# A change to a kernel

A Trainium2 kernel in Tile for eight cores. Each change is traced through the code before it is run; then its result is given, and at the end why.

## The inputs

From the reference program:

~~~python
D_MODEL = 1024
BATCH = 1
SEQ = 512
DEPTH = 2
GRID_W = 64
CTX_LEN = 256
D_MIX = D_MODEL
N_GROUPS_MIX = 4
GROUP_W = D_MIX // N_GROUPS_MIX
D_FF = 4 * D_MODEL
NORM_EPS = 1e-6
GN_EPS = 1e-5
CONV_K = 31
CONV_NORM_GROUPS = 4
RW_HEAD = 64
RW_HEADS = GROUP_W // RW_HEAD
RW_DECAY_LORA = 64
RW_A_LORA = 64
RW_GATE_LORA = 128
RW_LNX_EPS = 64e-5
POOL_WINDOWS = (2, 4, 8, 16)
POOL_CH = GROUP_W // len(POOL_WINDOWS)
MLA_HEADS = 4
MLA_NOPE = 64
MLA_ROPE = 32
MLA_V = 64
MLA_Q_RANK = 256
MLA_KV_RANK = 128
ROPE_BASE = 10000.0
Q_BLOCK = 128
N_CONV_IN = 2 * GROUP_W
N_POOL_IN = GROUP_W
N_Q_IN = MLA_Q_RANK
N_RW_IN = 3 * GROUP_W + RW_GATE_LORA + 2 * RW_DECAY_LORA + 2 * RW_A_LORA
N_KV_IN = MLA_KV_RANK + MLA_ROPE
OFF_POOL = N_CONV_IN
OFF_Q = OFF_POOL + N_POOL_IN
OFF_RW = OFF_Q + N_Q_IN
OFF_KV = OFF_RW + N_RW_IN
P_IN = OFF_KV + N_KV_IN
RW_R = 0
RW_K = GROUP_W
RW_V = 2 * GROUP_W
RW_G = 3 * GROUP_W
RW_W = RW_G + RW_GATE_LORA
RW_A = RW_W + 2 * RW_DECAY_LORA
~~~

The reference program's inputs, by name, type and shape, before any split over the cores:

~~~text
x: bfloat16 [1, 512, 1024]
c: bfloat16 [1, 1024]
ctx: bfloat16 [1, 256, 1024]
c_ctx: bfloat16 [1024]
ada_w: bfloat16 [2, 1024, 6144]
ada_b: bfloat16 [2, 6144]
norm1_g: bfloat16 [2, 1024]
norm2_g: bfloat16 [2, 1024]
w_in: bfloat16 [2, 1024, 2336]
w_out: bfloat16 [2, 1024, 1024]
conv_dw: bfloat16 [2, 31, 256]
conv_db: bfloat16 [2, 256]
conv_gn_g: bfloat16 [2, 256]
conv_gn_b: bfloat16 [2, 256]
conv_pw: bfloat16 [2, 256, 256]
pool_w: bfloat16 [2, 4, 64, 64]
pool_scale: bfloat16 [2, 256]
rw_mu_prev: bfloat16 [2, 1152]
rw_mu_next: bfloat16 [2, 1152]
rw_w0: bfloat16 [2, 2, 256]
rw_w2: bfloat16 [2, 2, 64, 256]
rw_a0: bfloat16 [2, 2, 256]
rw_a2: bfloat16 [2, 2, 64, 256]
rw_g2: bfloat16 [2, 128, 256]
rw_kk: bfloat16 [2, 256]
rw_ka: bfloat16 [2, 256]
rw_rk: bfloat16 [2, 4, 64]
rw_lnx_g: bfloat16 [2, 256]
rw_lnx_b: bfloat16 [2, 256]
mla_qn_g: bfloat16 [2, 256]
mla_wuq: bfloat16 [2, 256, 384]
mla_kvn_g: bfloat16 [2, 128]
mla_wukv: bfloat16 [2, 128, 512]
mlp_w1: bfloat16 [2, 1024, 4096]
mlp_w2: bfloat16 [2, 4096, 1024]
final_g: bfloat16 [1024]
~~~

## The kernel

This version passes the check below. Parts that the changes do not touch are left out, as marked.

~~~python
import contextlib
import numpy as np
import ml_dtypes
import concourse.bass as bass
from concourse import mybir
F = mybir.ActivationFunctionType
A = mybir.AluOpType
AX = mybir.AxisListType
BF = mybir.dt.bfloat16
F32 = mybir.dt.float32
G8 = [list(range(8))]
ALL8 = ("core_a", "core_b", "hbm")
HD = ("core_a", "core_b")
CDEC = 0.5 * float(np.exp(-0.5))
def input_shard_spec():
    return {
        "x": (None, ALL8, None),
        "ctx": (None, ALL8, None),
        "ada_w": (None, None, ALL8),
        "ada_b": (None, ALL8),
        "mlp_w1": (None, None, ALL8),
        "mlp_w2": (None, ALL8, None),
# ... lines 23 to 30 left out
def host_tables():
# ... lines 32 to 35 left out
    for c in range(8):
# ... lines 37 to 55 left out
        for g, w in enumerate((2, 4, 8, 16)):
            for n, base, off in ((512, 64 * c, 0), (256, 32 * c, 64)):
                tt = base + np.arange(64 if n == 512 else 32)
                lo = np.clip(tt - w // 2, 0, n)
                hi = np.clip(tt + w - w // 2, 0, n)
# ... lines 61 to 64 left out
    return cb.astype(ml_dtypes.bfloat16), cf
def bc(ap, axis, n):
    a = ap.unsqueeze(axis)
    shp = list(a.shape)
    shp[axis] = n
    return a.broadcast_to(shp)
def kernel(tc, ins, outs):
    nc = tc.nc
    V, S, P, T, DQ = nc.vector, nc.scalar, nc.gpsimd, nc.tensor, nc.sync
# ... lines 74 to 79 left out
    QS = [slice(0, 64), slice(64, 128)]
    MAN = {mybir.EngineType.PE, mybir.EngineType.DVE, mybir.EngineType.Activation, mybir.EngineType.Pool}
    MAN2 = {mybir.EngineType.PE, mybir.EngineType.DVE, mybir.EngineType.Activation}
    SYNC = mybir.DependencyInfo(mybir.DependencyClass.Sync, mybir.DependencyReason.DATA)
    hd64 = (pid // 2) * 64
    d64 = (pid % 2) * 64
    with tc.sbuf_pool(name="sb", bufs=1) as sb, tc.psum_pool(name="pA", bufs=4) as pA, \
            tc.psum_pool(name="pB", bufs=2) as pB, tc.psum_pool(name="pC", bufs=2) as pC:
        def st(name, shape, dt=BF, tag=None):
            return sb.tile(list(shape), dt, name=name, tag=tag or name)
        def pa(dt=F32):
            return pA.tile([128, 512 if dt == F32 else 1024], dt, tag="a", name="psa")
        def pb(dt=F32):
            return pB.tile([128, 512 if dt == F32 else 1024], dt, tag="b", name="psb")
        def pc(dt=F32):
            return pC.tile([128, 512 if dt == F32 else 1024], dt, tag="c", name="psc")
        def mm(out, lhsT, rhs, start=True, stop=True):
            return T.matmul(out, lhsT, rhs, start=start, stop=stop, skip_group_check=True)
        def tr(out, in_, ident):
            return T.transpose(out, in_, ident)
        def act(out, in_, f, **k):
            return S.activation(out, in_, f, **k)
        def tt(out, a, b, op, eng=None):
            return (eng or V).tensor_tensor(out=out, in0=a, in1=b, op=op)
        def ts(out, a, s1, s2, op0, op1=A.bypass, eng=None):
            return (eng or V).tensor_scalar(out, a, s1, s2, op0, op1)
        def stt(out, a, s, b, op0, op1):
            return V.scalar_tensor_tensor(out=out, in0=a, scalar=s, in1=b, op0=op0, op1=op1)
        def exchange(pairs):
            with tc.collective(replica_groups=G8, shared_outs=[o for o, _, _ in pairs], sems=1) as cc:
                (recv,) = cc.sems
                inc = 0
                for o, i, k in pairs:
                    inc += cc.remote_dma_broadcast_einops(o, i, remote_sem=recv, **k)
                cc.wait_inc(recv, inc, acquire=[o for o, _, _ in pairs])
# ... lines 115 to 120 left out
        RA = st("prowA", [32, 2, 128])
# ... lines 122 to 134 left out
        P.dma_start(out=cb[:], in_=cb_d[bass.ds(pid, 1)].rearrange("a p f -> (a p) f"))
        cf = st("cf", [128, 259], F32)
        P.dma_start(out=cf[:], in_=cf_d[bass.ds(pid, 1)].rearrange("a p f -> (a p) f"))
        TRI = cb[:, 0:128]
# ... lines 139 to 162 left out
        base = st("base", [128, 12, 128])
        V.tensor_copy(base[0:64, :, 64:128], bc(I2[0:64], 1, 12))
        pb3 = st("pb3", [128, 3, 771])
        P.memset(pb3[:, :, 0:1], 0.0)
# ... lines 167 to 187 left out
        SEG = ((0, 0, 64), (1, 64, 96))
        def load_params():
            R = st("prow", [85, 2, 128])
            Rm = st("prow_mu", [4, 1152], tag="Wt")
            Rh = st("prow_hd", [8, 64])
            P.dma_start(out=Rm[0:2, :], in_=ins["rw_mu_prev"][:, :])
            P.dma_start(out=Rm[2:4, :], in_=ins["rw_mu_next"][:, :])
            for j, ap in enumerate((ins["rw_kk"][:, :], ins["rw_ka"][:, :], ins["rw_a0"][:, 0], ins["rw_rk"][:, 0])):
                P.dma_start(out=Rh[2 * j:2 * j + 2, :], in_=ap)
            S.dma_start(out=R[0:62], in_=ins["conv_dw"][:].rearrange("l j (a p) -> (j a) l p", p=128))
            for r, nm in ((70, "mla_qn_g"), (72, "mla_kvn_g"), (62, "conv_db"), (64, "conv_gn_g"), (66, "conv_gn_b"), (68, "pool_scale"),
                          (73, "rw_lnx_g"), (75, "rw_lnx_b")):
                S.dma_start(out=R[r:r + (1 if nm == "mla_kvn_g" else 2)], in_=r128(ins[nm]))
            S.dma_start(out=R[77:85], in_=bc(ins["final_g"][:].rearrange("(k p) -> k p", p=128), 1, 2))
            SW = {}
            SW["w2d"] = st("w2d", [128, 2, 64])
            SW["a2d"] = st("a2d", [128, 2, 64])
            for h in range(2):
                P.dma_start(out=SW["w2d"][64 * h:64 * h + 64], in_=ins["rw_w2"][:, 0].rearrange("l p c -> p l c"))
                P.dma_start(out=SW["a2d"][64 * h:64 * h + 64], in_=ins["rw_a2"][:, 0].rearrange("l p c -> p l c"))
            SW["w0"] = st("w0", [1, 2, 64])
            P.dma_start(out=SW["w0"][:], in_=ins["rw_w0"][:, 0].unsqueeze(0))
            SW["poolw"] = st("poolw", [128, 2, 2, 128])
            V.memset(SW["poolw"][:], 0.0)
            pm = pb()
            Rg = st("prow_g", [4, 6, 64])
            for j, off in enumerate((d64 + 896, d64 + 1024, hd64, hd64 + 256, hd64 + 512, hd64 + 512)):
                V.tensor_copy(Rg[:, j, :], Rm[0:4, bass.ds(off, 64)])
            for g in range(3):
                mm(pm[:, 4 * g:4 * g + 4], Rg[:, 2 * g:2 * g + 2, :].rearrange("p a c -> p (a c)"), ident[0:4, 0:4])
            mm(pm[:, 12:16], Rm[0:4, 768:896], ident[0:4, 0:4])
            for q in QS:
                mm(pm[q, 16:24], Rh[:], ident[0:8, 0:8])
            parM = st("parM", [128, 24], F32)
            V.tensor_copy(parM[:], pm[:, 0:24])
            p = pb(BF)
            for l in range(2):
                tr(p[:, 96 * l:96 * l + 85], R[:, l, :], ident[0:85, 0:85])
            par = st("par", [128, 2, 85], F32)
            V.tensor_copy(par[:], p[:, 0:192].rearrange("p (l c) -> p l c", l=2)[:, :, 0:85])
            return par, parM, SW
        def load_poolw():
            for g in range(4):
                o = 64 * (g % 2)
                DQ.dma_start(out=SW["poolw"][o:o + 64, :, g // 2, o:o + 64], in_=ins["pool_w"][:, g].rearrange("l p c -> p l c"))
        def conv_diags(l, eng):
            cvd = st("cvd", [128, 62, 64])
            for j in range(0, 62, 16):
                n = min(16, 62 - j)
                tt(cvd[:, j:j + n, :], bc(I2, 1, n), bc(pars[:, l, j:j + n], 2, 64), A.mult, eng=eng)
            return cvd
        def load_in(l, dep=None):
            W = {}
            wi = ins["w_in"][l].rearrange("(k p) c -> p k c", p=128)
            W["rwg"] = st("w_rwg", [128, 8, 1152])
            for k in range(0, 8, 2):
                later(dep, W["rwg"][:, k:k + 2, :], wi[:, k:k + 2, 1024:2176])
            W["qkv"] = st("w_qkv", [128, 8, 416])
            later(dep, W["qkv"][:, :, 0:256], wi[:, :, 768:1024])
            later(dep, W["qkv"][:, :, 256:416], wi[:, :, 2176:2336])
            for nm in ("w2d", "a2d", "w0", "poolw"):
                W[nm] = SW[nm][:, l]
            return W
        def load_cp(l, W):
            wi = ins["w_in"][l].rearrange("(k p) c -> p k c", p=128)
            W["cp"] = st("w_cp", [128, 8, 768], tag="big2")
            for k in range(0, 8, 4):
                DQ.dma_start(out=W["cp"][:, k:k + 4, :], in_=wi[:, k:k + 4, 0:768])
        def later(dep, out, in_):
            d = DQ.dma_start(out=out, in_=in_)
            if dep is not None:
                tc.add_manual_dep(d.ins, dep.ins.name, SYNC, reason="weights behind the exchange")
        def load_mix(l, W, dep):
            W["wukv"] = st("wukv", [128, 512])
            later(dep, W["wukv"][:], ins["mla_wukv"][l])
            W["wuq"] = st("wuq", [128, 2, 384])
            later(dep, W["wuq"][:], ins["mla_wuq"][l].rearrange("(k p) c -> p k c", p=128))
            W["g2"] = st("g2", [128, 256])
            later(dep, W["g2"][:], ins["rw_g2"][l])
            W["pw"] = st("pw", [128, 2, 256])
            later(dep, W["pw"][:], ins["conv_pw"][l].rearrange("(k p) c -> p k c", p=128))
        def load_out(l, W, dep):
            W["out"] = st("w_out", [128, 8, 1024])
            wo = ins["w_out"][l].rearrange("(k p) c -> p k c", p=128)
            for k in range(0, 8, 2):
                later(dep, W["out"][:, k:k + 2, :], wo[:, k:k + 2, :])
        def load_mlp(l, W, dep):
            W["w1"] = st("w1", [128, 8, 512])
            w1 = ins["mlp_w1"][l].rearrange("(k p) c -> p k c", p=128)
            W["w2"] = st("w2", [128, 4, 1024])
            w2 = ins["mlp_w2"][l].rearrange("(k p) c -> p k c", p=128)
            for k in range(2):
                later(dep, W["w1"][:, 4 * k:4 * k + 4, :], w1[:, 4 * k:4 * k + 4, :])
            for k in range(2):
                later(dep, W["w2"][:, 2 * k:2 * k + 2, :], w2[:, 2 * k:2 * k + 2, :])
        def ada(l):
            if l == 0:
                aw = aw0
            else:
                aw = aw1["t"]
            p = pb()
            for m in range(6):
                for k in range(8):
                    mm(p[:, 4 * m:4 * m + 4], aw[:, k, 128 * m:128 * m + 128], svec[:, :, k], start=(k == 0), stop=(k == 7))
            mine = st("mod_mine", [128, 6, 2], F32)
            pv = p[:, 0:24].rearrange("p (m s) -> p m s", s=4)
            tt(mine[:], pv[:, :, 0:2], bc(parA[:, l, 16:22], 2, 2), A.add)
            tt(mine[:], mine[:], pv[:, :, 2:4], A.add)
            mod = st(f"mod{l}", [128, 8, 6, 2], F32)
            exchange([(mod[:], mine[:], dict(repeat="R p m s -> S p R m s"))])
            m6 = mod[:].rearrange("p r m s -> p (r m) s").rearrange("p (j k) s -> p j k s", k=8)
            gm = st(f"gm{l}", [128, 2, 8, 2], F32)
            for i, (j, r) in enumerate(((1, 0), (4, 8))):
                stt(gm[:, i], m6[:, j], 1.0, bc(parA[:, l, r:r + 8], 2, 2), A.add, A.mult)
            return m6, gm
        def rms_rep(n, pool=pa):
            sq = st("sq", [128, 8, 96])
            act(sq[:, :, 0:n], x[:, :, 0:n], F.Square)
            p = pool()
            for k in range(8):
                mm(p[0:n, 0:1], sq[:, k, 0:n], ones_c[:], start=(k == 0), stop=(k == 7))
            v = st("rv", [96, 1], F32)
            ts(v[0:n], p[0:n, 0:1], 1.0 / 1024, 1e-6, A.mult, A.add)
            r = st("rr", [96, 1], F32)
            tt(r[0:n], v[0:n], mhalf[0:n, 0:1], A.pow, eng=P)
            dg = st("dg", [96, 96], F32)
            ts(dg[0:n, 0:n], identf[0:n, 0:n], r[0:n], None, A.mult)
            p2 = pool()
            mm(p2[:, 0:n], ones_f[0:n, :], dg[0:n, 0:n])
            return p2
        def norm_mod(dst, pieces, gmi, m6, jb, n, done, lo=None):
            segs = [sg for sg in SEG if sg[1] < n]
            engs = {0: V, 1: P}
            xg = st("xg", [128, 8, 96], F32, tag="YB")
            for s, a, b in segs:
                tt(xg[:, :, a:b], x[:, :, a:b], bc(gmi[:, :, s], 2, b - a), A.mult, eng=engs[s])
            R = rms_rep(n)
            for i, pc in enumerate(pieces):
                for s, a, b in pc:
                    tt(xg[:, :, a:b], xg[:, :, a:b], bc(R[:, a:b], 1, 8), A.mult)
                for s, a, b in pc:
                    o_ = tt(dst(a, b), xg[:, :, a:b], bc(m6[:, jb, :, s], 2, b - a), A.add, eng=engs[s])
                    if s == 0:
                        last = o_
                done(i)
            if lo is not None:
                for s, a, b in segs:
                    e = engs[1 - s]
                    tt(xg[:, :, a:b], xg[:, :, a:b], bc(m6[:, jb, :, s], 2, b - a), A.add, eng=e)
                    tt(lo[:, :, a:b], xg[:, :, a:b], dst(a, b), A.subtract, eng=e)
            return last
        def resid(po, m0, nm, a0, pc, m6, jg):
            tmp = st("rtmp", [128, 8, 64], F32, tag="hid")
            for s, a, b in pc:
                t = tmp[:, 0:nm, 0:b - a]
                xs = x[:, m0:m0 + nm, a:b]
                tt(t, po[:, :, a - a0:b - a0], bc(m6[:, jg, m0:m0 + nm, s], 2, b - a), A.mult)
                last = tt(xs, xs, t, A.add)
            return last
        def layer(l, W, m6, gm, hooks):
            NT = 96 if l == 0 else 64
            HT = NT // 2
            par = pars[:, l]
            muc = lambda g, j: parM[:, 4 * g + 2 * j + l:4 * g + 2 * j + l + 1]
            hdc = lambda j: parM[:, 16 + 2 * j + l:17 + 2 * j + l]
            NB = 3 if l == 0 else 2
            h = st("h", [128, 8, 96])
            hlo = st("hlo", [128, 8, 96], tag="Z1")
            hlast = norm_mod(lambda a, b: h[:, :, a:b], [SEG], gm[:, 0], m6, 0, 96, lambda i: None, hlo)
            hooks["normed"](hlast)
            wr = W["rwg"]
            wrk = wr[:, :, 0:512].rearrange("p k (a h c) -> p k h a c", a=2, h=4)
            wwa = wr[:, :, 896:1152].rearrange("p k (a d c) -> p k d a c", a=2, d=2)
            def fm(ps, j, w):
                for k in range(8):
                    wk = w(k)
                    if len(wk.shape) == 2:
                        mm(ps[:, 96 * j:96 * j + 96], wk, h[:, k, :], start=(k == 0), stop=(k == 7))
                    else:
                        for a in range(2):
                            mm(ps[64 * a:64 * a + 64, 96 * j:96 * j + 96], wk[:, a], h[:, k, :], start=(k == 0), stop=(k == 7))
            src = st("srcW", [128, 3, 8, 96], tag="hid")
            sv = src[:].rearrange("p m (h d) t -> p h d m t", d=2)
            own = st("own5", [128, 5, 96])
            with tc.manual_schedule(engines=MAN):
# ... lines 373 to 377 left out
                t3 = lambda p, a, b: p[:, 96 * a:96 * b].rearrange("p (a t) -> p a t", t=96)
                S.copy(sv[:, :, :, 0, :], bc(t3(p1, 0, 2), 1, 4))
                V.tensor_copy(sv[:, 0:3, :, 1, :], bc(t3(p1, 2, 5), 2, 2))
                fm(p2, 0, lambda k: wrk[:, k, 3])
                for a in range(2):
                    fm(p2, 1 + a, lambda k: wr[:, k, 512 + 128 * a:640 + 128 * a])
                S.copy(sv[:, 3, :, 1, :], bc(p2[:, 0:96], 1, 2))
                V.tensor_copy(src[:, 2, 0:4, :], bc(p2[:, 96:192], 1, 4))
                S.copy(src[:, 2, 4:8, :], bc(p2[:, 192:288], 1, 4))
                exchange([(pb3[:, m, a:b].rearrange("p (R t) -> p R t", R=8), src[:, m, :, c:d], dict(rearrange="R p S t -> S p R t"))
                          for m in range(3) for a, b, c, d in ((258, 770, 0, 64), (1, 257, 64, 96))])
                pq = pb()
                for a, hs in enumerate((h, hlo)):
                    for k in range(8):
                        mm(pq[0:96, 0:416], hs[:, k, :], W["qkv"][:, k, :], start=(a + k == 0), stop=(a + k == 8))
                p3_ = pc()
                for j in range(4):
                    fm(p3_, (2, 3, 0, 1)[j], lambda k: W["cp"][:, k, 128 * (2, 3, 0, 1)[j]:128 * (2, 3, 0, 1)[j] + 128])
            ms_ = tc.manual_schedule(engines=MAN)
            ms_.__enter__()
            with (tc.issue_after(hooks["prev"].ins) if hooks["prev"] else contextlib.nullcontext()):
                dgs = []
                for g in range(3):
                    M = 128
# ... lines 402 to 405 left out
                    for s, col in ((0, muc(g, 0)[0:M]), (1, c0[0:M]), (2, muc(g, 1)[0:M])):
                        if g == 2:
                            ts(dg[:, s, :], I2, col, hmask, A.mult, A.mult)
                        else:
                            ts(dg[:, s, :], I2, col, None, A.mult)
                    dgs.append(dg)
# ... lines 412 to 421 left out
            def rope(dst, src, nh, n, tmpname, eng=V):
                t1 = st(tmpname + "a", [96, nh, 32], F32)
                t2 = st(tmpname + "b", [96, nh, 32], F32)
                tt(t1[0:n], src, bc(cosT[0:n], 1, nh), A.mult, eng=eng)
                for a in range(2):
                    for j in range(2):
                        o, q_ = 16 * a + 8 * j, 16 * a + 8 * (1 - j)
                        tt(t2[0:n, :, o:o + 8], src[:, :, q_:q_ + 8], bc(sinT[0:n, o:o + 8], 1, nh), A.mult, eng=eng)
                tt(dst, t1[0:n], t2[0:n], A.add, eng=eng)
            def stack(dst, src, lo_at, eng=V):
                hi = [j for j in range(3) if j != lo_at]
                for j in hi:
                    eng.tensor_copy(dst[:, :, j, :], src)
                tt(dst[:, :, lo_at, :], src, dst[:, :, hi[0], :], A.subtract, eng=eng)
            kv = {}
            def kv_thread():
# ... lines 438 to 448 left out
                QN = st("QN", [128, 3, 2, 96])
                yield
                qg = st("qg", [128, 3, 96], F32, tag="s2")
                tt(qg[:], pt[:, 0:288].rearrange("p (i t) -> p i t", t=96), bc(par[:, 70:73], 2, 96), A.mult)
                S.copy(QN[:, :, 0, :], qg[:])
                tt(QN[:, :, 1, :], qg[:], QN[:, :, 0, :], A.subtract, eng=P)
# ... lines 455 to 462 left out
                yield
                ckv = st("ckv", [128, 8, 2, 96])
                ckt = st("ckt", [96, 8, 128])
                krT = st("krT", [96, 8, 96])
                exchange([(ckv[:], QN[:, 2], dict(repeat="R p a t -> S p R a t")),
                          (krT[:], krm[:], dict(repeat="R p t -> S p R t")),
                          (ckt[:], ctm[:], dict(repeat="R p t -> S p R t"))])
                kv["t"] = QN, ckv, ckt, krT
            def own_thread():
                tcg = st("tcg", [128, 192], F32)
                act(tcg[:], p3_[:, 192:384], F.Tanh, scale=0.5)
                stt(own[:, 0:2, :].rearrange("p a t -> p (a t)"), tcg[:], 1.0, p3_[:, 0:192], A.add, A.mult)
                yield
                p4_ = pc()
                for a in range(2):
                    fm(p4_, a, lambda k: W["cp"][:, k, 512 + 128 * a:640 + 128 * a])
                fm(p4_, 2, lambda k: wr[:, k, 768:896])
                S.copy(own[:, 2:5, :].rearrange("p a t -> p (a t)"), p4_[:, 0:288])
                exchange([(Eall[:, 1:9], own[:], dict(repeat="R p f t -> S p R f t"))])
            def groupnorm(src_ps, eps, nm):
                s6 = st(nm + "s6", [96, 4, 6], F32)
                mv = st(nm + "mv", [96, 4, 2], F32)
                for g in range(4):
                    V.bn_stats(s6[0:NT, g, :], src_ps[:, 64 * g:64 * g + 64])
                    V.bn_aggr(mv[0:NT, g, :], s6[0:NT, g, :])
                ve = st(nm + "ve", [96, 4], F32)
                ts(ve[0:NT], mv[0:NT, :, 1], eps, None, A.add)
                rs = st(nm + "rs", [96, 4], F32)
                tt(rs[0:NT], ve[0:NT], mhalf[0:NT, 0:4], A.pow, eng=P)
                yield
                xh = st(nm + "xh", [96, 256])
                for g in range(4):
                    ts(xh[0:NT, 64 * g:64 * g + 64], src_ps[:, 64 * g:64 * g + 64], mv[0:NT, g, 0:1], rs[0:NT, g:g + 1], A.subtract, A.mult)
                return xh
            yd = {}
            u5 = st("u5", [128, 5, 3, 62])
            up = u5[:, 2:4]
            pgs = u5[:, 4]
            uc = u5[:, 0:2]
            def pool_thread():
                def nslot(s, a):
                    return Eall[:, bass.ds(pid + s, 1), :, a:a + 15].rearrange("p o f t -> p (o f) t")
                P.tensor_copy(u5[:, :, 0, 15:62], own[:, :, 0:47])
                P.tensor_copy(u5[:, :, 1, 0:47], own[:, :, 17:64])
                P.tensor_copy(u5[:, :, 0, 0:15], nslot(0, 49))
                P.tensor_copy(u5[:, :, 1, 47:62], nslot(2, 0))
                if NB == 3:
                    P.tensor_copy(u5[:, :, 2, 15:47], own[:, :, 64:96])
                    P.tensor_copy(u5[:, :, 2, 0:15], nslot(0, 81))
# ... lines 512 to 559 left out
            def conv_thread():
                cv = st("cv", [128, 2, 96])
                pcv = pc()
                for a in range(2):
                    for j in range(31):
                        for q in QS:
                            mm(pcv[q, 96 * a:96 * a + NT], hooks["cvd"][q, 2 * j + a, :], uc[q, a, 0:NB, j:j + 32], start=(j == 0), stop=(j == 30))
                        if j % 6 == 5:
                            yield
                    act(cv[:, a, 0:NT], pcv[:, 96 * a:96 * a + NT], F.Identity, scale=0.5, bias=par[:, 62 + a:63 + a])
                yd["cv"] = True
                yield
                pt = pa(BF)
# ... lines 573 to 599 left out
            def att_thread():
# ... lines 601 to 610 left out
                def hilo(dst, ps, direct=False):
                    if direct:
                        S.copy(dst[0], ps)
                        tt(dst[1], ps, dst[0], A.subtract)
                        return
                    f = st("hlf", [128, 2, 96], F32, tag="tcg")
                    S.copy(f[:, :, 0:NT], ps)
                    S.copy(dst[0], f[:, :, 0:NT])
                    tt(dst[1], f[:, :, 0:NT], dst[0], A.subtract, eng=P)
# ... lines 620 to 628 left out
                qn2 = st("qn2", [128, 2, 2, 96])
                hilo((qn2[:, 0, :, 0:NT], qn2[:, 1, :, 0:NT]), pqn[:, 0:192].rearrange("p (a t) -> p a t", t=96)[:, :, 0:NT], True)
                yield
                qab = st("qab", [128, 2, 4, 96])
# ... lines 633 to 661 left out
                PT = st("PT", [96, 8, 384], tag="hid")
                def score(dst, n_, hh, t0, t1, r0, r1, k0, k1):
                    a, b = ((qab[:, 0, hh, t0:t1], ckv[:, r0:r1, 0, k0:k1]), (qab[:, 1, hh, t0:t1], ckv[:, r0:r1, 0, k0:k1]),
                            (qab[:, 0, hh, t0:t1], ckv[:, r0:r1, 1, k0:k1]), (qrT[:, hh, t0:t1], krT[:, r0:r1, k0:k1]))[n_]
                    return mm(dst, a, b, start=(n_ == 0), stop=(n_ == 3))
                def softmax(parts, name, pr):
                    mx = st("mx" + name, [128, 3], F32)
                    sm = st("sm" + name, [128, 3], F32)
# ... lines 670 to 681 left out
                    return sm[:, 2:3]
                def flip(pr, o, pool):
                    pt = pool(BF)
                    for r in range(8):
                        tr(pt[0:96, 128 * r:128 * r + 128], pr[:, r, :], ident[:])
                    V.tensor_copy(PT[:, :, o:o + 128], pt[0:96, :].rearrange("p (r t) -> p r t", r=8))
                yat = st("yat", [128, 2, 96])
                ol = st("ol", [128, 384])
                yt = st("yt", [128, 3, 64])
                yd["yat"] = yat
                def out_rows(pool, c, n, inv, put):
                    pol = pool()
                    for r in range(8):
                        mm(pol[:, 0:128], ckt[:, r, :], PT[:, r, 128 * c:128 * c + 128], start=(r == 0), stop=(r == 7))
                    S.copy(ol[:, 128 * c:128 * c + 128], pol[:, 0:128])
                    yield
                    po = pool()
                    for i in range(128 // n):
                        mm(po[n * i:n * i + n, 0:64], ol[:, 128 * c + n * i:128 * c + n * i + n], wkv4[:, i if n == 32 else 2 * c + i, 1, :])
                    act(yt[:, c, :], po[:, 0:64], F.Copy, scale=inv)
                    yield
                    put(pool(BF))
                def pair(hp, sp, pool):
                    s1, s2 = sp(), sp()
# ... lines 706 to 711 left out
                    pr = sb.tile([128, 8, 96], BF, name="pr", tag="pr", bufs=2)
                    inv = yield from softmax([(s1[:, 0:384], pr[:, 0:4, :]), (s2[:, 0:384], pr[:, 4:8, :])], f"l{hp}", pr)
                    flip(pr, 128 * hp, pool)
                    yield
                    def put(pt):
                        for e in range(2):
                            q = slice(64 * e, 64 * e + 64)
                            tr(pt[q, 0:64], yt[q, hp, :], ident[q, q])
                        S.copy(yat[:, hp, 0:64], pt[:, 0:64])
                    yield from out_rows(pool, hp, 64, inv, put)
                def context(pool):
                    s1 = pool()
                    for n_ in range(4):
                        for hh in range(4):
                            score(s1[32 * hh:32 * hh + 32, 0:256], n_, hh, 64, 96, 0, 8, 64, 96)
                    yield
                    prc = sb.tile([128, 8, 96], BF, name="pr", tag="pr", bufs=2)
                    P.memset(prc[:], 0.0)
                    inv = yield from softmax([(s1[:, 0:256], prc[:, :, 64:96])], "c", prc)
                    flip(prc, 256, pool)
                    yield
                    def put(pt):
                        tr(pt[0:64, 0:128], yt[:, 2, :], ident[:])
                        for e in range(2):
                            S.copy(yat[64 * e:64 * e + 64, :, 64:96], pt[0:64, 0:128].rearrange("p (h e t) -> p h e t", e=2, t=32)[:, :, e, :])
# ... lines 737 to 741 left out
            def runs(r, g, o, n):
                if o + 128 * n <= 771:
                    return pb3[r, g, o:o + 128 * n].rearrange("q (i u) -> q i u", u=128)[:, :, 0:64]
                return pb3[r, g, o - 64:o - 64 + 128 * n].rearrange("q (i u) -> q i u", u=128)[:, :, 64:128]
            def shift2(g):
                z = [pa(), pa()]
                for i0, n, o in ((0, 2, 0), (2, 4, 257)):
                    for t in range(3):
                        for p in range(2):
                            for r in range(2):
                                mm(z[r][QS[p], 64 * i0:64 * i0 + 64 * n], dgs[g][QS[r], t, :], runs(QS[r], g, o + 64 * p + t, n), start=(t == 0), stop=(t == 2))
                return z
            lo = slice(64, 128)
            DM, DC = 0, 0
# ... lines 756 to 758 left out
            BV = st("BV", [128, 12, 64])
# ... lines 760 to 812 left out
            EC = st("EC", [64, 6, 2], F32)
            ECf = st("ECf", [64, 12], F32)
            ECb = st("ECb", [64, 12], F32)
            YB = st("YB", [64, 2, 12, 64])
            threads = dict(kv=kv_thread(), own=own_thread(), pool=pool_thread(), conv=conv_thread(), att=att_thread(), val=value_thread())
            def fill(nm, n=1):
                for _ in range(n):
                    if next(threads[nm], 0) == 0:
                        return
            fill("kv", 2)
            fill("own")
            zw, za = shift2(0)
            fill("kv")
            th = st("th", [128, 384])
            act(th[:], zw[:, 0:384], F.Tanh)
# ... lines 828 to 831 left out
            S.copy(zks[:], zk[:, 0:384])
            fill("kv")
            pw_ = pa()
            mm(pw_[:, 0:384], ones_r[:], bc(W["w0"], 1, 6), start=True, stop=False)
            for i in range(6):
                for q in QS:
                    mm(pw_[q, 64 * i:64 * i + 64], th[q, 64 * i:64 * i + 64], W["w2d"][q], start=False, stop=True)
            pal = pa()
            for q in QS:
                mm(pal[q, 0:384], W["a2d"][q], zal[q, :])
            sg = st("sgw", [128, 384])
            act(sg[:], pw_[:, 0:384], F.Tanh, scale=0.5)
            kkr = st("kkr", [128, 384])
            ts(kkr[:], zks[:], hdc(0), None, A.mult)
# ... lines 846 to 851 left out
            lw = st("lw", [128, 6, 64])
            ts(lw[:].rearrange("p i k -> p (i k)"), sg[:], -CDEC, -CDEC, A.mult, A.add)
            ssk = pa()
            for i in range(6):
# ... lines 856 to 870 left out
            dD = st("dD", [128, 6, 64])
            tt(dD[:], bc(I2, 1, 6), bc(D2[:], 2, 64), A.mult)
            fill("kv", 2)
            pD = pa()
            for q in QS:
# ... lines 876 to 883 left out
            tt(t1[:], kkr[:], av[:], A.mult)
            fill("att", 1)
            kkn = st("kkn", [128, 384])
            tt(kkn[:], kkr[:], pD[:, 0:384], A.mult)
            AR = st("AR", [128, 6, 2, 64])
            BK = st("BK", [128, 6, 2, 64])
# ... lines 890 to 892 left out
            tt(rkd[:], zrs[:], kd[:], A.mult, eng=P)
            fill("own")
            def warm(ps, n):
                for _ in range(n):
                    mm(ps[:, 0:512], ident[:], wsrc[:, 0:512])
            def mmp(d, lhsT, rhs, i0=0, n=6):
                ps = pa()
                w = rhs(0, QS[0]).shape[-1]
                warm(ps, d)
                for i in range(i0, i0 + n):
                    for q in QS:
                        first = mm(ps[q, w * (i - i0):w * (i - i0) + w], lhsT(i, q), rhs(i, q))
                if d < 0:
                    hooks["gathered"](first)
                return ps[:, 0:w * n].rearrange("p (i t) -> p i t", t=w)
            sel = lambda t: (lambda i, q: t[q, i, :])
            flat2 = lambda t: (lambda i, q: t[q, i].rearrange("p a t -> p (a t)"))
            Q = st("Q0", [128, 6, 64])
            U = st("U0", [128, 6, 64])
            Uo = st("Uo", [128, 6, 64])
            AA = st("AA", [128, 6, 128])
            Z = st("Z0", [128, 6, 128])
# ... lines 915 to 925 left out
            for hh in range(2):
                sl = slice(3 * hh, 3 * hh + 3)
                tt(Q[:, sl, :], pvs[hh][:, :, 0:64], bc(mQA[:, 0:64], 1, 3), A.mult)
                tt(U[:, sl, :], pus[hh][:, :, 0:64], bc(mUR[:, 0:64], 1, 3), A.mult)
                S.copy(AA[:, sl, 64:128], pvs[hh][:, :, 64:128])
                S.copy(zraw[:, sl, :], pus[hh])
            tt(M1[:], Q[:], bc(I2, 1, 6), A.add)
            tt(Uo[:], zraw[:, :, 0:64], bc(mUo, 1, 6), A.mult, eng=P)
            tt(Z[:, :, 0:64], zraw[:, :, 64:128], bc(mINC, 1, 6), A.mult, eng=P)
            tt(AA[:, :, 64:128], AA[:, :, 64:128], bc(mQA[:, 64:128], 1, 6), A.mult, eng=P)
            fill("pool")
            def ev(name, ps, eng, add=None):
                t = st(name, [128, 6, 64], tag=dict(N1="U0", NT1="Q0", N2="U2", NT2="Q2", NT4="U4", M2="tha", M3="kkr").get(name, name))
                if add is not None:
                    tt(t[:], ps, add[:], A.add)
                elif eng is S:
                    S.copy(t[:], ps)
                else:
                    V.tensor_copy(t[:], ps)
                return t
            def zstep(lhsT, Zi, name, neg=False):
                Zn = st(name, [128, 6, 128], tag=dict(Z2="Z0").get(name, name))
                for hh in range(2):
                    sl = slice(3 * hh, 3 * hh + 3)
                    pz = mmp(DM if hh == 0 else 0, sel(lhsT), sel(Zi), 3 * hh, 3)
                    if neg:
                        stt(Zn[:, sl, :], Zi[:, sl, :], -1.0, pz, A.mult, A.subtract)
                    else:
                        tt(Zn[:, sl, :], pz, Zi[:, sl, :], A.add)
                return Zn
            pu, pv = mmp(DM, sel(Q), sel(U)), mmp(0, sel(U), sel(Q))
            U2, Q2 = ev("U2", pu, S), ev("Q2", pv, V)
            fill("val")
            fill("att")
            pT = pc(BF)
            for i in range(6):
                for q in QS:
# ... lines 963 to 967 left out
            S.copy(AA[:, :, 0:64], pT[:, 384:768].rearrange("p (i t) -> p i t", t=64))
            fill("val")
            M3 = ev("M3", mmp(DM, sel(U4), sel(M2)), V, M2)
            fill("val")
            fill("att")
            pn, pnt = mmp(DM, sel(M3), sel(Uo)), mmp(0, sel(Uo), sel(M3))
            N, NT_ = ev("N1", pn, S), ev("NT1", pnt, V)
            Z1 = st("Z1", [128, 6, 128])
            for hh in range(2):
                pz = mmp(0, sel(M3), sel(Z), 3 * hh, 3)
                (S.copy if hh else V.tensor_copy)(Z1[:, 3 * hh:3 * hh + 3, :], pz)
            fill("val")
            fill("att")
            pn, pnt = mmp(DM, sel(NT_), sel(N)), mmp(0, sel(N), sel(NT_))
            N2, NT2 = ev("N2", pn, S), ev("NT2", pnt, S)
            Z2 = zstep(NT_, Z1, "Z2")
            fill("val")
            fill("att")
            NT4 = ev("NT4", mmp(DM, sel(N2), sel(NT2)), S)
            fill("val")
            Z3 = zstep(NT2, Z2, "Z1")
            fill("val")
            Z = zstep(NT4, Z3, "Z2", neg=True)
            fill("val", 2)
            fill("conv")
            Wt = st("Wt", [128, 12, 128])
            Wv = Wt[:].rearrange("q (g i p) t -> q g i p t", p=2, g=2)
            pwg = []
            for g in range(2):
                pws = [pb(), pb()] if g else [pa(), pa()]
                for ii in range(3):
                    for p in range(2):
                        mm(pws[p][:, 128 * ii:128 * ii + 128], ident[:], base[:, 6 * g + 2 * ii + p, :], start=(ii == 0), stop=False)
                pwg.append(pws)
            for g in range(2):
                pws = pwg[g]
                for ii in range(3):
                    for p in range(2):
                        mm(pws[p][:, 128 * ii:128 * ii + 128], AA[QS[p], 3 * g + ii, :], Z[QS[p], 3 * g + ii, :], start=False, stop=True)
                V.tensor_copy(Wv[:, g, :, 0, :], pws[0][:, 0:384].rearrange("q (i t) -> q i t", t=128))
                S.copy(Wv[:, g, :, 1, :], pws[1][:, 0:384].rearrange("q (i t) -> q i t", t=128))
# ... lines 1009 to 1014 left out
            FILL = [("val", "conv"), ("val", "att"), ("h0",), ("h0",), ("h0",), ("h0", "pool"), ("h0", "conv"), ("h0", "conv", "pool"), ("h0", "conv"), ("h0", "conv", "pool"), ("h0", "conv", "conv")]
            def y_part(c, lhsT, rhs):
                b = c // 6
                mm(pys[b][0:64, 64 * (c % 6):64 * (c % 6) + 64], lhsT, rhs, start=(b not in begun), stop=True)
                begun.add(b)
            for n in range(12):
# ... lines 1021 to 1030 left out
                if n < 11:
                    for nm in FILL[n]:
                        fill(nm)
            S.copy(YB[:, 0, 0:6, :].rearrange("p c t -> p (c t)"), pys[0][0:64, 0:384])
            V.tensor_copy(YB[:, 0, 6:12, :].rearrange("p c t -> p (c t)"), pys[1][0:64, 0:384])
            def rwkv_out_thread():
                yrp = pa()
                for hh in range(4):
                    for d in range(2):
                        mm(yrp[0:NT, 64 * hh:64 * hh + 64], YR[:, 2 * hh + d, 0, 0:NT], I2[0:64, :], start=(d == 0), stop=(d == 1))
                xhr = yield from groupnorm(yrp[0:NT, 0:256], 64e-5, "rg_")
                yield
                pbs = pa()
                for hh in range(4):
                    for d in range(2):
                        mm(pbs[64 * (hh % 2):64 * (hh % 2) + 64, 96 * (hh // 2):96 * (hh // 2) + NT], I2[0:64, :], YR[:, 2 * hh + d, 1, 0:NT], start=(d == 0), stop=(d == 1))
                yield
                pt = pa(BF)
                for a in range(2):
                    tr(pt[:, 96 * a:96 * a + NT], xhr[0:NT, 128 * a:128 * a + 128], ident[0:NT, 0:NT])
                yield
                yrw = st("yrw", [128, 2, 96])
                yrt = st("yrt", [128, 2, 96], F32)
                for a in range(2):
                    act(yrt[:, a, 0:NT], pt[:, 96 * a:96 * a + NT], F.Identity, scale=par[:, 73 + a:74 + a], bias=par[:, 75 + a:76 + a])
                    tt(yrt[:, a, 0:NT], yrt[:, a, 0:NT], pbs[:, 96 * a:96 * a + NT], A.add)
                tt(yrw[:, :, 0:NT], yrt[:, :, 0:NT], yd["gate"][:, :, 0:NT], A.mult)
                yd["yrw"] = yrw
            YR = st("YR", [64, 8, 2, 96])
            prs = [(YR[:, :, a, 0:64], YB[:, a, 4:12, :], dict(rearrange="R v S t -> S v R t")) for a in range(2)]
            if l == 0:
                prs += [(YR[:, :, a, 64:96], YB[:, a, 0:4, :].rearrange("v c (u t) -> v (c u) t", t=32),
                         dict(rearrange="R v S t -> S v R t")) for a in range(2)]
            ms_.__exit__(None, None, None)
            ms_ = tc.manual_schedule(engines=MAN2)
            ms_.__enter__()
            exchange(prs)
            hooks["mixed"]()
            mper = 512 // NT if l else 4
            pos = []
            def out_part(po, m0, parts, first):
                for m in range(m0, m0 + mper):
                    for k, src in parts:
                        mm(po[:, NT * (m - m0):NT * (m - m0) + NT], W["out"][:, k, 128 * m:128 * m + 128], src[:, k % 2, 0:NT],
                           start=(first and m == m0 and k == 0), stop=(k == 3))
            def out_thread():
                for i in range(8 // mper):
                    pos.append(pb())
                for i in range(8 // mper):
                    out_part(pos[i], mper * i, [(k, yd[("ycv", "", "ypl")[k // 2]]) for k in (0, 1, 4, 5)], True)
                    yield
                for i in range(8 // mper):
                    out_part(pos[i], mper * i, [(k, yd["yat"]) for k in (6, 7)], False)
                yield
            threads["out"] = out_thread()
            ORDER = """h1 h1 pool pool conv* h1 h1 pool conv conv h1 h1 h1 h0 h1 hc conv h0 h1 hc conv hc h1 conv h0 hc h1 conv hc h1 rwo
                out out hc rwo rwo hc out rwo rwo"""
            threads["rwo"] = rwkv_out_thread()
            for nm in ORDER.split():
                if nm == "conv*":
                    while not yd.get("cv"):
                        fill("conv")
                elif nm in threads:
                    fill(nm)
            yrw = yd["yrw"]
            for i, po in enumerate(pos):
                out_part(po, mper * i, ((2, yrw), (3, yrw)), False)
                resid(po[:, 0:mper * NT].rearrange("p (m t) -> p m t", t=NT), mper * i, mper, 0, [sg for sg in SEG if sg[1] < NT], m6, 2)
            ms_.__exit__(None, None, None)
            PCS = [[(0, 0, 48)], [(0, 48, 64), (1, 64, 96)]] if l == 0 else [[(0, 0, 32)], [(0, 32, 64)]]
            h2 = [st(f"h2_{c}", [128, 8, HT], tag=("kkn", "zks")[c]) for c in range(2)]
            NP8 = 64 * HT
            blk = [hflat[:, NP8 * c:NP8 * c + NP8].rearrange("p (r k t) -> p r k t", r=8, k=8) for c in range(2)]
            def send(c):
                exchange([(blk[c], h2[c][:], dict(repeat="R p k t -> S p R k t"))])
            n2last = norm_mod(lambda a, b: h2[a // HT][:, :, a % HT:a % HT + b - a], PCS, gm[:, 1], m6, 3, NT, send)
            hooks["normed2"](n2last)
            NC = 8 * HT
            hid = st("hid", [128, 4, 2, 8, HT])
            for c in range(2):
                for m in range(4):
                    ph = pa()
                    for k in range(8):
                        first = mm(ph[:, 0:NC], W["w1"][:, k, 128 * m:128 * m + 128], blk[c][:, :, k, :], start=(k == 0), stop=(k == 7))
                        if c == m == k == 0:
                            hooks["gathered2"](first)
                    rl = sb.tile([128, 384], BF, name="rl", tag="rl", bufs=3)
                    act(rl[:, 0:NC], ph[:, 0:NC], F.Relu)
                    tt(hid[:, m, c].rearrange("p r t -> p (r t)"), rl[:, 0:NC], rl[:, 0:NC], A.mult)
            mo = st("mo", [128, 2, 8, 8, HT], tag="big2")
            for c in range(2):
                for m in range(8):
                    ph = pa()
                    for k in range(4):
                        mm(ph[:, 0:NC], W["w2"][:, k, 128 * m:128 * m + 128], hid[:, k, c].rearrange("p r t -> p (r t)"), start=(k == 0), stop=(k == 3))
                    dst = mo[:, c, :, m, :]
                    src = ph[:, 0:NC].rearrange("p (r t) -> p r t", t=HT)
                    if m % 2:
                        S.copy(dst, src)
                    else:
                        V.tensor_copy(dst, src)
                exchange([(blk[c], mo[:, c], dict(rearrange="R p S m t -> S p R m t"))])
            for c in range(2):
                pr = pb()
                for r in range(8):
                    mm(pr[:, 0:NC], ident[:], blk[c][:, r], start=(r == 0), stop=(r == 7))
                hooks["end"] = resid(pr[:, 0:NC].rearrange("p (m t) -> p m t", t=HT), 0, 8, HT * c, PCS[c], m6, 5)
        m60, gm0 = ada(0)
        pars, parM, SW = load_params()
        W0 = load_in(0)
        load_cp(0, W0)
        load_mix(0, W0, None)
        load_poolw()
        aw1, nx, cvds = {}, {}, {}
        def normed0(inst):
            with tc.issue_after(inst.ins):
                hk0["cvd"] = conv_diags(0, V)
        def gathered0(inst):
            load_out(0, W0, inst)
            aw1["t"] = st("ada_w", [128, 8, 768], tag="big2")
            src = ins["ada_w"][1].rearrange("(k p) c -> p k c", p=128)
            for m in range(3):
                later(inst, aw1["t"][:, :, 256 * m:256 * m + 256], src[:, :, 256 * m:256 * m + 256])
            load_mlp(0, W0, inst)
            nx["W"] = load_in(1, inst)
        def mixed0():
            nx["mod"] = ada(1)
        def gathered2_0(inst):
            load_mix(1, nx["W"], inst)
            load_out(1, nx["W"], inst)
        def normed2_0(inst):
            with tc.issue_after(inst.ins):
                hk1["cvd"] = conv_diags(1, V)
        hk0 = dict(prev=None, wsrc=pb3[:].rearrange("p a t -> p (a t)"), normed2=normed2_0, normed=normed0, gathered=gathered0, mixed=mixed0, gathered2=gathered2_0)
        hk1 = dict(normed2=lambda i: None, normed=lambda i: None, gathered=lambda i: load_mlp(1, nx["W"], i), mixed=lambda: None, gathered2=lambda i: None)
        layer(0, W0, m60, gm0, hk0)
        load_cp(1, nx["W"])
        hk1["wsrc"] = hk0["wsrc"]
        hk1["prev"] = hk0["end"]
        layer(1, nx["W"], *nx["mod"], hk1)
        R = rms_rep(64)
        xo = st("xo", [128, 8, 64], tag="h")
        xr = st("xr", [128, 8, 96], F32, tag="YB")
        tt(xr[:, :, 0:64], x[:, :, 0:64], bc(R[:, 0:64], 1, 8), A.mult)
        for k in range(8):
            ts(xo[:, k, :], xr[:, k, 0:64], pars[:, 0, 77 + k:78 + k], None, A.mult)
        pt = pa(BF)
        for k in range(8):
            tr(pt[0:64, 128 * k:128 * k + 128], xo[:, k, :], ident[:])
        om = st("om", [64, 1024], tag="ckt")
        V.tensor_copy(om[:], pt[0:64, 0:1024])
        oall = st("oall", [64, 8, 1024], tag="w_out")
        exchange([(oall[:], om[:], dict(repeat="R p f -> S p R f"))])
        DQ.dma_start(out=outs[0][0].rearrange("(r p) f -> p r f", p=64), in_=oall[:])
~~~

## The check

Each version is built for the chip and then run in the instruction-level simulator with its race detector on. The run must end, and the outputs must be finite and agree with the reference within bounds. A version can fail by a data race, a semaphore race, a deadlock, NaN or inf, wrong values, a read of memory that it has not written, or a refusal by the build. The simulator fills memory that was never written with NaN and refuses most reads of bytes that still belong to an earlier tile. Tile gives a tile its slot at its first write; tiles of one tag take their slots in the order in which the code first writes them, while other ready work may be reordered; a deadlock over slots is found when the kernel is built.

## Change 1, to the kernel above

~~~diff
--- before.py
+++ after.py
@@ -295,6 +295,7 @@
             tt(mine[:], mine[:], pv[:, :, 2:4], A.add)
             mod = st(f"mod{l}", [128, 8, 6, 2], F32)
             exchange([(mod[:], mine[:], dict(repeat="R p m s -> S p R m s"))])
+            yield
             m6 = mod[:].rearrange("p r m s -> p (r m) s").rearrange("p (j k) s -> p j k s", k=8)
             gm = st(f"gm{l}", [128, 2, 8, 2], F32)
             for i, (j, r) in enumerate(((1, 0), (4, 8))):
@@ -336,13 +337,13 @@
                     tt(xg[:, :, a:b], xg[:, :, a:b], bc(m6[:, jb, :, s], 2, b - a), A.add, eng=e)
                     tt(lo[:, :, a:b], xg[:, :, a:b], dst(a, b), A.subtract, eng=e)
             return last
-        def resid(po, m0, nm, a0, pc, m6, jg):
-            tmp = st("rtmp", [128, 8, 64], F32, tag="hid")
+        def resid(po, m0, nm, a0, pc, m6, jg, rt, eng=None):
             for s, a, b in pc:
-                t = tmp[:, 0:nm, 0:b - a]
+                t = rt[:, m0:m0 + nm, a:b]
+                tt(t, po[:, :, a - a0:b - a0], bc(m6[:, jg, m0:m0 + nm, s], 2, b - a), A.mult)
+            for s, a, b in pc:
                 xs = x[:, m0:m0 + nm, a:b]
-                tt(t, po[:, :, a - a0:b - a0], bc(m6[:, jg, m0:m0 + nm, s], 2, b - a), A.mult)
-                last = tt(xs, xs, t, A.add)
+                last = tt(xs, xs, rt[:, m0:m0 + nm, a:b], A.add, eng=eng)
             return last
         def layer(l, W, m6, gm, hooks):
             NT = 96 if l == 0 else 64
@@ -484,6 +485,7 @@
                 mv = st(nm + "mv", [96, 4, 2], F32)
                 for g in range(4):
                     V.bn_stats(s6[0:NT, g, :], src_ps[:, 64 * g:64 * g + 64])
+                for g in range(4):
                     V.bn_aggr(mv[0:NT, g, :], s6[0:NT, g, :])
                 ve = st(nm + "ve", [96, 4], F32)
                 ts(ve[0:NT], mv[0:NT, :, 1], eps, None, A.add)
@@ -1065,7 +1067,6 @@
             ms_ = tc.manual_schedule(engines=MAN2)
             ms_.__enter__()
             exchange(prs)
-            hooks["mixed"]()
             mper = 512 // NT if l else 4
             pos = []
             def out_part(po, m0, parts, first):
@@ -1074,28 +1075,38 @@
                         mm(po[:, NT * (m - m0):NT * (m - m0) + NT], W["out"][:, k, 128 * m:128 * m + 128], src[:, k % 2, 0:NT],
                            start=(first and m == m0 and k == 0), stop=(k == 3))
             def out_thread():
+                for nm in ("pool", "conv"):
+                    fill(nm, 40)
                 for i in range(8 // mper):
                     pos.append(pb())
                 for i in range(8 // mper):
                     out_part(pos[i], mper * i, [(k, yd[("ycv", "", "ypl")[k // 2]]) for k in (0, 1, 4, 5)], True)
                     yield
+                for nm in ("h0", "h1", "hc"):
+                    if nm in threads:
+                        fill(nm, 40)
                 for i in range(8 // mper):
                     out_part(pos[i], mper * i, [(k, yd["yat"]) for k in (6, 7)], False)
                 yield
             threads["out"] = out_thread()
-            ORDER = """h1 h1 pool pool conv* h1 h1 pool conv conv h1 h1 h1 h0 h1 hc conv h0 h1 hc conv hc h1 conv h0 hc h1 conv hc h1 rwo
-                out out hc rwo rwo hc out rwo rwo"""
+            ORDER = """h1 h1 conv* h1 pool h1 pool conv h1 conv ada h1 h1 pool rwo conv h0 h1 rwo h0 conv h1 rwo hc conv h0 rwo hc h1 conv rwo hc
+                h1 h0 out hc h1 out hc out rwo"""
             threads["rwo"] = rwkv_out_thread()
             for nm in ORDER.split():
                 if nm == "conv*":
                     while not yd.get("cv"):
                         fill("conv")
+                elif nm == "ada":
+                    hooks["mixed"]()
                 elif nm in threads:
                     fill(nm)
+            fill("rwo", 9)
+            fill("out", 9)
             yrw = yd["yrw"]
+            rt = st("rtmp", [128, 8, 96], F32, tag="hid")
             for i, po in enumerate(pos):
                 out_part(po, mper * i, ((2, yrw), (3, yrw)), False)
-                resid(po[:, 0:mper * NT].rearrange("p (m t) -> p m t", t=NT), mper * i, mper, 0, [sg for sg in SEG if sg[1] < NT], m6, 2)
+                resid(po[:, 0:mper * NT].rearrange("p (m t) -> p m t", t=NT), mper * i, mper, 0, [sg for sg in SEG if sg[1] < NT], m6, 2, rt, V if i else P)
             ms_.__exit__(None, None, None)
             PCS = [[(0, 0, 48)], [(0, 48, 64), (1, 64, 96)]] if l == 0 else [[(0, 0, 32)], [(0, 32, 64)]]
             h2 = [st(f"h2_{c}", [128, 8, HT], tag=("kkn", "zks")[c]) for c in range(2)]
@@ -1130,12 +1141,19 @@
                     else:
                         V.tensor_copy(dst, src)
                 exchange([(blk[c], mo[:, c], dict(rearrange="R p S m t -> S p R m t"))])
+            rt = st("rtmp", [128, 8, 96], F32, tag="hid")
             for c in range(2):
                 pr = pb()
                 for r in range(8):
                     mm(pr[:, 0:NC], ident[:], blk[c][:, r], start=(r == 0), stop=(r == 7))
-                hooks["end"] = resid(pr[:, 0:NC].rearrange("p (m t) -> p m t", t=HT), 0, 8, HT * c, PCS[c], m6, 5)
-        m60, gm0 = ada(0)
+                hooks["end"] = resid(pr[:, 0:NC].rearrange("p (m t) -> p m t", t=HT), 0, 8, HT * c, PCS[c], m6, 5, rt)
+        def finish_ada(g):
+            while True:
+                try:
+                    next(g)
+                except StopIteration as e:
+                    return e.value
+        m60, gm0 = finish_ada(ada(0))
         pars, parM, SW = load_params()
         W0 = load_in(0)
         load_cp(0, W0)
@@ -1154,7 +1172,8 @@
             load_mlp(0, W0, inst)
             nx["W"] = load_in(1, inst)
         def mixed0():
-            nx["mod"] = ada(1)
+            nx["ada"] = ada(1)
+            next(nx["ada"])
         def gathered2_0(inst):
             load_mix(1, nx["W"], inst)
             load_out(1, nx["W"], inst)
@@ -1167,7 +1186,7 @@
         load_cp(1, nx["W"])
         hk1["wsrc"] = hk0["wsrc"]
         hk1["prev"] = hk0["end"]
-        layer(1, nx["W"], *nx["mod"], hk1)
+        layer(1, nx["W"], *finish_ada(nx["ada"]), hk1)
         R = rms_rep(64)
         xo = st("xo", [128, 8, 64], tag="h")
         xr = st("xr", [128, 8, 96], F32, tag="YB")
~~~

### Trace

1. Hunks in order.
 - `ada`: a `yield` after the `mod{l}` exchange; `m6` and `gm{l}` follow it.
 - `resid`: takes `rt` and `eng`; multiplies first, then adds on `eng`; tag "hid" moves to the caller.
 - `groupnorm`: four `bn_stats`, then four `bn_aggr`, on `s6`, `mv`.
 - `layer`: `hooks["mixed"]()` moves from after `exchange(prs)` to the word "ada" in `ORDER`; PSUM tag "b", SBUF tags "mod_mine", "mod1", "big2".
 - `out_thread`: drains "pool", "conv", then "h0", "h1", "hc".
 - New `ORDER`, then `fill("rwo", 9)` and `fill("out", 9)`.
 - `rt` [128,8,96] F32 for both uses of `resid`; the first call's add is on Pool.
 - `finish_ada` drives the generator; `mixed0` keeps it in `nx["ada"]`.

2. Generator values. `next(g)` on `ada(0)` runs matmuls, adds and exchange; the second `next` computes `gm0`, and StopIteration carries `(m6, gm)`. For `ada(1)`, `next(nx["ada"])` stops at the yield and `finish_ada(nx["ada"])` resumes it once. Does layer 1 unpack the same two values? `layer(1, nx["W"], *finish_ada(nx["ada"]), hk1)` receives two. In layer 1 the word "ada" calls `mixed=lambda: None`. Closed.

3. Can `mod1` or `ada_w` be reused before use? Around the `ada_w` of layer 1, tag "big2" has writers cp(0), `ada_w`, `mo`, cp(1). The `ada(1)` matmuls read `ada_w` within `ORDER`, ahead of `mo`. `mod1` is a tag of its own, as is `gm1`. The late reader is a traced access, so the wait for the gather covers it. Closed.

4. `rt` shape. 8·96·4 = 3072 bytes per partition; tag "hid" already holds `hid`, 4·2·8·48·2 = 6144, and `PT`, 8·384·2 = 6144. No growth.

5. `resid` indices, layer 0, attention output: `mper` = 4. i=0: m0=0, pieces (0,0,64) and (1,64,96), writing `rt[:, 0:4, 0:96]`. i=1: `rt[:, 4:8, 0:96]`. Layer 1: `mper` = 512//64 = 8, one call, `rt[:, 0:8, 0:64]`. MLP, layer 0: c=0 has (0,0,48), a0=0; c=1 has (0,48,64) and (1,64,96), a0=48, so the PSUM columns are 0:16 and 16:48. Each added byte was multiplied into `rt` by the same call. No unwritten bytes are read.

6. Is the Pool operand legal? `tt(xs, xs, rt[...], A.add, eng=eng)` has only SBUF operands; the PSUM operand `po` stays in the multiply on V. The Trainium skill's PSUM page bars GpSimd from PSUM, and this does not touch it. `V if i else P` puts i=0 on Pool, and i=1 writes other m columns on V. `norm_mod` then reads `x` through tracked accesses. The MLP calls pass no `eng`, `eng or V` gives V, and `hooks["end"]` remains a Vector instruction for `issue_after`.

7. Slot order of "hid": `srcW`, `PT`, `rtmp`, `hid`, `rtmp`. Could `rtmp` be written while a `PT` reader is still to be issued? `PT` is read in `out_rows`, in threads h0, h1, hc. `fill("out", 9)` ends `out_thread`, which runs `fill(nm, 40)` on each of them, and `rt` comes after. All readers precede its first write. The next `hid` waits for Pool's read of `rt`, which depends only on earlier work. Closed.

8. Nested fills. A yield gives None, and `None == 0` is false, so 40 steps go on until exhaustion returns the default 0. No thread printed here fills "out", so no generator re-enters itself. `fill("rwo", 9)` covers rwo's five steps: two around `groupnorm`, one after `pbs`, one after `pt`, then the end. The word list already has six. `yd["yrw"]` exists when read.

9. Does rwo start too early? It reads `YR`, assigned before `threads["rwo"]` and acquired in `exchange(prs)`. Step 5 reads `yd["gate"]`, whose writer is not printed. Total "pool" steps are 1 + 3 + 3 = 7 in both versions, and in the new order all three of the last come before the first rwo. The value thread is filled only before `ORDER`. If either sets the gate, it is set in time. If `conv_thread` set it in an unseen line, the order could matter; not guessed.

10. `groupnorm`. `bn_aggr` of g reads `s6[g]`, written earlier on V, with tracked semaphores. Values are the same.

11. PSUM tag "b", two slots. `pos` takes its slots at first write: `pos[0]` at the first "out", `pos[1]` at the second (layer 0). Words after the first "out": hc, h1, out, hc, out, rwo. Does hc then ask for "b" with both held? In the passing order hc ran after "out out", its steps 6 and 7. `context` has yields after s1, after flip, two in `out_rows`, and at least one in `softmax`, a generator, so step 6 exists and still calls `pool`. Had that been `pb`, PE would have waited for a slot freed only by the closing `resid`. So hc's pool is not `pb`, and the new steps 4 to 7 are safe in the same way.

12. h1 had 12 steps before "out" and now has 11, with the twelfth between the first and second "out". If its pool is `pb`, one slot is still free, because `pos[1]` is unwritten. The put's `S.copy` frees it. h0 had 9 + 3 = 12 and now has 9 + 4. Closed.

13. `ada(1)` asks for `pb()` after five h1 steps. Does h1 hold both "b" slots there? If its `sp` is `pb` and s1, s2 still await `softmax`, PE would wait at ada's matmul in manual order while the releasing reads stand later: a deadlock. The pool arguments (lines 737 to 741), the yields in `pair` and `softmax` itself are left out. Printed lines neither show nor exclude this, so it stays open.

14. PSUM tag "a", four slots. rwo holds one or two (`yrp`, or `pbs` with `pt`), and each frees within its own later steps. The conv transpose takes one. h0 is nine steps in before `ORDER`. Pressure rises, but no printed line shows four held by threads that wait on each other.

15. The exchange order is the same on every core: `prs`, then `mod1`. Each has its own semaphore block and acquire list, and Pool is outside `MAN2`, so its adds are placed by dependencies. No race found.

16. Weighing. No certain fault appears. The riskiest changed access with printed evidence is Pool's add into `x` from the shared `rt`, closed by the SBUF-only operands and by the fills that end before `rt`. The remaining danger is step 13's slot wait for ada's `pb()`, which rests on lines left out. The forecast is a pass, with deadlock as the main alternative.

Verdict before the run: it passes the check (chance of passing: 70 in 100).

### Result

The version passed the check.

## Why change 1 passed

A near version read memory that it had not written, or went out of bounds:

~~~text
concourse.bass_interp.WorkerFailure: Worker process crashed during simulation: 1 (exit code 1), 2 (exit code 1), 3 (exit code 1), 4 (exit code 1), 5 (exit code 1), 6 (exit code 1), 7 (exit code 1), 8 (exit code 1)
Worker 1 raised RuntimeError: Attempt to read data for sbuf tensor yat_1406 (id: 155) accessed memory that's partially uninitialized
(The other workers' errors are in this exception's `raised`, and on stderr.)
~~~

From that version to this one:

~~~diff
--- before.py
+++ after.py
@@ -1076,4 +1076,6 @@
                            start=(first and m == m0 and k == 0), stop=(k == 3))
             def out_thread():
+                for nm in ("pool", "conv"):
+                    fill(nm, 40)
                 for i in range(8 // mper):
                     pos.append(pb())
@@ -1081,4 +1083,7 @@
                     out_part(pos[i], mper * i, [(k, yd[("ycv", "", "ypl")[k // 2]]) for k in (0, 1, 4, 5)], True)
                     yield
+                for nm in ("h0", "h1", "hc"):
+                    if nm in threads:
+                        fill(nm, 40)
                 for i in range(8 // mper):
                     out_part(pos[i], mper * i, [(k, yd["yat"]) for k in (6, 7)], False)
@@ -1096,4 +1101,6 @@
                 elif nm in threads:
                     fill(nm)
+            fill("rwo", 9)
+            fill("out", 9)
             yrw = yd["yrw"]
             rt = st("rtmp", [128, 8, 96], F32, tag="hid")
~~~

The place most easily broken is the last pass of `out_thread`, which multiplies by `yd["yat"]` over `src[:, k % 2, 0:NT]`, 96 columns in layer 0. Columns 64:96 are written only by the context thread's `put`.

With the old `ORDER`, hc ran seven steps before the third "out". The new one gives it three before the first "out" and two more before the third: five.

Before `put`, `context` has its own yields after s1 and after flip, and two in `out_rows`. With at least one in `softmax` (body left out), the `put` falls in step six or later. h1 still gets 12 steps and h0 13 instead of 12.

The near version lacks `for nm in ("h0", "h1", "hc")` with `fill(nm, 40)`. The simulator stopped it on `yat_1406`, "partially uninitialized". The message names the tensor, not the columns; that the gap is 64:96 in layer 0 is likely, from the step count.

In this version that loop stands directly before the matmuls that read `yat`, so the attention threads are drained and their copies come first in program order. The deciding rule: in straight code, a dependency that Tile itself draws can order a read only after a write already traced. On a chip: not run.

The trace in hindsight. The forecast was right. Steps 7 and 8 used the drain, for the "hid" slot and for nested generators, and step 11 placed hc steps six and seven, but no step asked who writes `yat` before the last `out_part`. The pass therefore rested on true reasons that miss the main risk; step 16 ranked Pool's add into `x` highest instead.

Step 13's doubt over `ada`'s `pb()` is settled: the build found no deadlock. Step 9's doubt over the gate is settled as well, since rwo met it written. Steps 9 and 11 to 14 leaned on left-out lines.

To carry over. When a hand-written order of generator steps is changed, recount for each thread how many steps run before the first reader of its output, and look for a drain directly ahead of that reader.
